# A change to a kernel

A Trainium2 kernel in raw Bass. Each change is traced through the code before it is run; then its result is given, and at the end why.

## The inputs

From the reference program:

~~~python
D_MODEL = 1024
BATCH = 1
SEQ = 2048
DEPTH = 1
D_MIX = D_MODEL
D_A = D_MIX // 4
D_B = D_MIX // 4
D_C = D_MIX // 2
A_HEADS = 4
A_HEAD_DIM = D_A // A_HEADS
SGU_CHUNK = 128
CONV_WIDTH = 31
C_HEADS = 4
C_HEAD_DIM = D_C // C_HEADS
HGRN_CHUNK = 64
LN_EPS = 1e-5
DEEPNORM_ALPHA = (2 * DEPTH) ** 0.25
DEEPNORM_BETA = (8 * DEPTH) ** -0.25
SPLIT_SIZES = (D_A, D_A, D_A, D_B, D_B, D_B, D_C, D_C, D_C, D_C)
D_IN = 3 * D_A + 3 * D_B + 4 * D_C
_first_inputs = first_inputs
_narrow_inputs = first_inputs
D_MIX_2 = D_MODEL
POOL_WINDOWS = (2, 4, 8, 16)
N_POOL_GROUPS = len(POOL_WINDOWS)
POOL_WIDTH = D_MIX_2 // 4
POOL_GROUP = POOL_WIDTH // N_POOL_GROUPS
DIFF_WIDTH = D_MIX_2 // 2
DIFF_HEAD_DIM = 64
DIFF_HEADS = DIFF_WIDTH // (2 * DIFF_HEAD_DIM)
SB_WIDTH = D_MIX_2 - POOL_WIDTH - DIFF_WIDTH
SB_HEAD_DIM = 64
SB_HEADS = SB_WIDTH // SB_HEAD_DIM
D_IN_2 = POOL_WIDTH + 3 * DIFF_WIDTH + 3 * SB_WIDTH
D_FF = -(-(8 * D_MODEL) // (3 * 256)) * 256
Q_BLOCK = 128
def setup_inputs(seed=0):
    out = dict(first_inputs(seed))
    for name, value in second_inputs(seed + 1).items():
        if name != "x":
            out[name + "_2"] = value
    return out
def setup_inputs(seed=0):
    import zlib
    import numpy as np
    out = dict(_drawn_inputs(seed))
    spreads = {}
    factors = {'lam_q2_2': 64.0, 'lam_k2_2': 64.0}
    for name, (base, spread) in spreads.items():
        noise = np.random.default_rng([zlib.crc32(name.encode()), seed]).standard_normal(out[name].shape)
        drawn = base * np.exp(spread * noise) if base else spread * noise
        out[name] = __import__('jax').numpy.asarray(drawn.astype(out[name].dtype))
    for name, factor in factors.items():
        out[name] = (out[name] * factor).astype(out[name].dtype)
    return out
~~~

## The kernel

This version passes the check below. Parts that the changes do not touch are left out, as marked.

~~~python
from contextlib import ExitStack
import concourse.bass as bass
from concourse import mybir
import numpy as np
ACT = mybir.ActivationFunctionType
ALU = mybir.AluOpType
AX = mybir.AxisListType
F32 = mybir.dt.float32
F32R = mybir.dt.float32r
BF16 = mybir.dt.bfloat16
I32 = mybir.dt.int32
S, D, T, F = 2048, 1024, 1024, 2816
NT = T // 128
ALPHA = 2.0 ** 0.25
# ... lines 15 to 29 left out
class Done:
    __slots__ = ("q", "fn", "waits", "used", "val", "dma")
    @property
    def sem(self):
        return self.dma[0] if self.dma else self.q.sem
# ... lines 35 to 44 left out
class Queue:
    def __init__(self, sem):
        self.sem, self.ops = sem, []
    def __call__(self, fn, *waits):
        o = Done()
        o.q, o.fn, o.waits, o.used, o.val, o.dma = self, fn, list(flat(waits)), False, 0, None
# ... lines 51 to 65 left out
    def emit(self, e):
        seen = {}
        for o in self.ops:
# ... lines 69 to 80 left out
            if o.dma:
                ins.then_inc(o.dma[0], 16)
            elif o.used:
                ins.then_inc(self.sem, 1)
class Slot:
    def __init__(self, ap=None, sem=None):
        self.ap, self.free, self.sem, self.n = ap, [], sem, 0
def take(slot):
    while slot.free is None:
        yield "blocked"
    w, slot.free = slot.free, None
    return w
def grab(slot):
# ... lines 94 to 100 stand in the diff
    PE, ACTQ, DVE, POOL, SP = (Queue(sem(n)) for n in ("s_pe", "s_act", "s_dve", "s_pool", "s_sp"))
    C0 = 1152
    off = C0
    R0 = C0 + 10240
    small = {}
    def const(name, shape, dt=F32):
        nonlocal off
        n = int(np.prod(shape)) * (2 if dt == BF16 else 4)
        small[name] = sb(name, shape, off, dt)
        off += -(-n // 32) * 32
        return small[name]
# ... lines 112 to 122 left out
    OML = const("oml", [4])
    DG = const("dg", [1])
    MHALF = const("mhalf", [1])
    NLAM = const("nlam", [1])
    ST1 = const("st1", [8, 6])
# ... lines 128 to 137 stand in the diff
    IDF = pc("ident")
    RING = 3
    RH = sb("ring_hi", [RING, 1024], R0, F32R)
    RL = sb("ring_lo", [RING, 1024], R0 + 12288, F32R)
    RAW = sb("ring_raw", [3, 1024], R0 + 24576)
    A0 = R0 + 36864
    B0 = A0 + 65536
    W0 = B0 + 65536
# ... lines 146 to 161 left out
    CT = sb("ct", [8, 256], B0 + 32768 + 20480)
# ... lines 163 to 166 left out
    XR = sb("xres", [8, 1024], W0)
    HT = sb("htmp", [1024], W0 + 32768)
    REP = [sb(f"rep{i}", [1024], W0 + 36864 + 4096 * i) for i in range(3)]
    SH = [sb(f"sh{i}", [1024], A0 + 8192 + 8192 * i, F32R) for i in range(3)]
    SL = [sb(f"sl{i}", [1024], A0 + 12288 + 8192 * i, F32R) for i in range(3)]
    VST = sb("vst", [2, 8, 128], A0 + 40960)
# ... lines 173 to 193 stand in the diff
    FG = sb("fg", [1024], W0 + 45056)
    TMPC = sb("tmpc", [256], W0)
    LAMT = sb("lamt", [4, 64], W0 + 1024)
    ROWT = sb("rowt", [768], W0 + 2048)
    ONES = sb("ones", [128], W0 + 8192)
    RW = sb("rw", [512], W0 + 9216)
    LJ = sb("lj", [64], W0 + 12288)
    SM = sb("sm", [32], W0 + 13312)
    PSALL = ctx.enter_context(nc.psum_tensor("ps", [128, 4096], F32))
    PS = [PSALL[:, 512 * i:512 * i + 512] for i in range(8)]
    BK = [Slot(PS[i]) for i in range(8)]
    x1s = nc.dram_tensor("x1_scr", [16, 128, 1024], F32, kind="Internal").ap()
    ksc = nc.dram_tensor("k_scr", [6, 2, 128, 2048], F32, kind="Internal").ap()
    qsc = nc.dram_tensor("q_scr", [6, 2, 128, 1024], F32, kind="Internal").ap()
    vsc = nc.dram_tensor("v_scr", [6, 128, 16, 128], F32, kind="Internal").ap()
    dsems = {}
    def dma(q, key, dst, src, *waits):
        if key not in dsems:
            dsems[key] = [sem("d_" + key), 0, None]
        d = dsems[key]
        o = q(lambda e: e.dma_start(dst, src), d[2], *waits)
        d[1] += 16
        o.dma = (d[0], d[1])
        d[2] = o
        return o
    def fence():
        return [q.last() for q in (PE, ACTQ, DVE, POOL) if q.last()] + [d[2] for d in dsems.values()]
# ... lines 221 to 223 left out
    tt = lambda q, o, a, b, op, *w: q(lambda e: e.tensor_tensor(o, a, b, op=op), *w)
    ts = lambda q, o, a, s1, s2, op0, op1, *w: (
        q(lambda e: e.tensor_scalar(o, a, s1, s2, op0=op0, op1=op1), *w) if op1 is not None
        else q(lambda e: e.tensor_scalar(o, a, s1, None, op0=op0), *w))
    stt = lambda o, a, s, b, op0, op1, *w, **kw: DVE(
        lambda e: e.scalar_tensor_tensor(o, a, s, b, op0=op0, op1=op1, **kw), *w)
    mm = lambda o, l, r, start, stop, *w: PE(lambda e: e.matmul(o, l, r, start=start, stop=stop), *w)
    tr = lambda o, i, *w: PE(lambda e: e.transpose(o, i, IDF[0:i.shape[0], 0:i.shape[0]]), *w)
    def split(src, hi, lo, he, le, *waits):
        if he == "pool":
            a = ts(POOL, hi, src, 1.0, 0.0, ALU.mult, ALU.add, *waits)
        elif he == "act":
            a = copy(hi, src, *waits)
        else:
            a = ts(DVE, hi, src, 1.0, 0.0, ALU.mult, ALU.add, *waits)
        b = tt(POOL if le == "pool" else DVE, lo, src, f32(hi), ALU.subtract, a, *waits)
        return [a, b]
    def products(o, pairs, *waits):
        n = len(pairs)
        for i, (ah, al, bh, bl, w) in enumerate(pairs):
            mm(o, ah, bh, i == 0, False, w, *(waits if i == 0 else ()))
# ... lines 245 to 247 left out
    def rsqrt(o, a, mul, eps, *waits):
        n = a.shape[1]
        t = ts(POOL, o, a, mul, eps, ALU.mult, ALU.add, *waits)
        return tt(POOL, o, o, MHALF[:, 0:1].to_broadcast([128, n]), ALU.pow, t)
    jobs, where = [], {}
    def job(name, src, dst=None, gate=None, eng=("pool", "pool")):
        where[name] = len(jobs)
        jobs.append(dict(src=src, dst=dst, gate=gate, eng=eng, done=None, slot=None))
# ... lines 256 to 281 left out
        src = raw[n % 3].ap
# ... lines 283 to 291 left out
    def get(name, ahead=2):
        n = where[name]
        while ptr["split"] <= n:
            if not split_next():
                yield "blocked"
        while ptr["split"] < min(len(jobs), n + ahead + 1):
            if not split_next():
                break
        return jobs[n]
    gates = {}
    gate = lambda name: (lambda: gates.get(name))
    for hf in range(2):
# ... lines 304 to 307 left out
        nb = 0
# ... lines 309 to 318 left out
        for k in range(8):
            job(f"wo1{hf}{k}", wo1[k], (AH[:, k, :], AL[:, k, :]), gate(f"wo1{hf}"),
                ("act", "dve") if k % 2 else ("pool", "pool"))
        nb = 0
        for name in ORDER2:
            for p in range(2 if name[1] == "v" else 1):
# ... lines 325 to 339 stand in the diff
    t_lam = dma(ACTQ, "lam", LAMT[:, :, :], lam.rearrange("p (h t) -> p h t", h=4))
    t_row = dma(ACTQ, "row", ROWT[0:1, :], rows)
    POOL(lambda e: e.memset(MHALF[:, :], -0.5))
    t_one = POOL(lambda e: e.memset(ONES[:, :], 1.0))
    POOL(lambda e: e.memset(CH[:, :, :], 0.0))
# ... lines 345 to 363 left out
    t_nlam = ts(DVE, NLAM[:, :], SM[:, 28:29], 0.2, -1.0, ALU.add, ALU.mult, t)
# ... lines 365 to 373 left out
    BK[7].free, BK[6].free = [t], [t_b2]
    setup = [t_par, t_init, t_wt, t_idb, t_mc, t_ms, t_dg, t_lb, t_nlam, t_b2, t_one]
    setup_w = fence()
    def run(*threads):
        live = [[g, w] for g, w in threads]
        idle = 0
        while live:
            moved = False
            for it in list(live):
                for _ in range(it[1]):
                    try:
                        if next(it[0]) == "blocked":
                            break
                        moved = True
                    except StopIteration:
                        live.remove(it)
# ... lines 390 to 395 stand in the diff
        dense = [0, 1, 2]
        nd = [0]
        ev = {}
# ... lines 399 to 404 stand in the diff
        yfree = list(wfree)
        def bank(lst=dense, n=nd):
            b = lst[n[0] % len(lst)]
            n[0] += 1
            w = yield from take(BK[b])
            return b, w
        def feature(name):
            blk = yield from get(f"w1{hf}{name}0")
            wh, wl = blk["hl"]
            for c in range(2):
                b, w = yield from bank()
                xs = []
# ... lines 417 to 428 left out
        def pair(name, dst, func, w0):
# ... lines 430 to 432 left out
            for tp in range(4):
                b, w = yield from bank()
                for s in range(2):
                    ti = 2 * tp + s
                    tc_ = slice(128 * ti, 128 * ti + 128)
                    xs = []
# ... lines 439 to 455 left out
        def evac1(name, c, b, t):
            cs = slice(512 * c, 512 * c + 512)
            kind, i = name[:-1], int(name[-1])
# ... lines 459 to 487 left out
            ev.setdefault(name, []).append(e)
            return
            yield
        def dense1():
            for name in ORDER1:
                if name in ("i0", "i1"):
                    i = int(name[1])
                    w = yield from take(ibuf[i])
                    yield from pair(name, IB[i], ACT.Copy, w)
                elif name == "av0":
                    w = yield from take(ibuf[0])
# ... lines 499 to 505 left out
        def hgrn():
            stl_free, sct_free, kt_free, tb_free, kb_free, sb_free = [], [], [], [], [], []
            if True:
                z1 = POOL(lambda e: e.memset(STL[:, :, :], 0.0), wfree)
                z2 = POOL(lambda e: e.memset(SCT[:, :, :], 0.0), wfree)
                stl_free, sct_free = [z1], [z2]
                kt_free = tb_free = kb_free = sb_free = list(wfree)
            for h in range(4):
                fb, qb, gb = FB[h % 2], QB[h % 2], GB[h % 2]
                ib, ic = IB[h // 2], 128 * (h % 2)
                yield from until(f"f{h}")
                yield from until(f"q{h}")
                t_f = ts(DVE, fb[:, :], fb[:, :], OML[:, h:h + 1], LB[:, h:h + 1], ALU.mult, ALU.add, ev[f"f{h}"])
                t_k = ts(DVE, KB[:, :], fb[:, :], -1.0, 1.0, ALU.mult, ALU.add, t_f, kb_free)
                rdy = [t_k] + ev[f"q{h}"]
                tl, tn = fb[:, :], 1024
# ... lines 522 to 624 left out
                sq = []
# ... lines 626 to 628 left out
                r = DVE(lambda e: e.tensor_reduce(SS[:, 0:8], KT[:, :, :], axis=AX.X, op=ALU.add), sq, ydone.get("ss"))
# ... lines 630 to 652 left out
                while w is None:
                    yield "blocked"
                    w = ydone.get("conv")
                for g in range(2):
                    cs = slice(512 * g, 512 * g + 512)
                    ydone[4 + h, g] = split(TB[:, cs], BH[:, 4 + h, cs], BL[:, 4 + h, cs], "pool", "dve", yt[g], w)
                tb_free = ydone[4 + h, 0] + ydone[4 + h, 1]
                yield
            ydone["hgrn"] = [t_o, r, kt_free, tb_free, sb_free, stl_free, sct_free]
        def level(c, qb, tl, tn, to, t, upd, tb_free):
            n = 1024 // (2 * c)
# ... lines 664 to 673 left out
        def conv():
# ... lines 675 to 677 left out
            hs = []
            for i in range(2):
                hs.append(ts(POOL, HC[i][:, 0:30], CH[:, i, :], 1.0, 0.0, ALU.mult, ALU.add, t_init, yfree))
            last = [None, None]
            for j in range(31):
                for i in range(2):
                    src = HC[i][:, j:j + 1024]
                    w = pc("conv_w", 31 * i + j, 1)
                    if j == 0:
                        last[i] = ts(DVE, ACC[i][:, :], src, w, pc("conv_b", i, 1), ALU.mult, ALU.add,
# ... lines 688 to 707 left out
            bs = [DVE(lambda e, n=n: e.bn_stats(ST1[:, n, :], CT[:, n, :]), cts[n // 2]) for n in range(8)]
            bs = [DVE(lambda e, n=n: e.bn_aggr(ST2[:, n, :], ST1[:, n, :]), bs[n]) for n in range(8)]
# ... lines 710 to 731 left out
            ydone["conv"] = [accf, t, hist, cy_free, cs_free]
        def sgu():
            while "st" not in ydone:
                yield "blocked"
            yield from until("av0", 4)
            va = IB[0]
            bs = [DVE(lambda e, n=n: e.bn_stats(ST1[:, n, :], va[:, n, :]), ev["av0"][n // 2], ydone["st"])
                  for n in range(8)]
            bs = [DVE(lambda e, n=n: e.bn_aggr(ST2[:, n, :], ST1[:, n, :]), bs[n]) for n in range(8)]
            r = rsqrt(RS[:, 8:16], ST2[:, :, 1], 1.0, 1e-5, bs)
            nr = [ts(DVE, va[:, n, :], va[:, n, :], ST2[:, n, 0:1], RS[:, 8 + n:9 + n], ALU.subtract, ALU.mult,
                     r, bs[n]) for n in range(8)]
# ... lines 744 to 768 left out
            ydone["sgu"] = fence()
        return [(dense1(), 1), (hgrn(), 1), (conv(), 1), (sgu(), 1)]
    spill, kspill, vspill = {}, {}, {}
    def project(hf, which, OH, OL, ready, start, hT, xdone, after_a, after_b):
# ... lines 773 to 779 stand in the diff
            gr = [dma(ACTQ, "rep0", REP2[:, :], rep[3], wfree)]
# ... lines 781 to 787 stand in the diff
        hrow = {}
        def stage_a(t):
            tc_ = slice(128 * t, 128 * t + 128)
            es = []
            for n in range(2):
                b = 2 * (t % 2) + n
                w = yield from take(BK[b])
                ns = slice(512 * n, 512 * n + 512)
                pr = []
                for k in range(8):
                    j = yield from get(f"wo{which}{hf}{k}", 0)
# ... lines 799 to 815 stand in the diff
                a = stt(x, x, ST2[:, t, 0:1], REP[0][:, :], ALU.subtract, ALU.mult, a, es, gr[0])
                a = stt(s.ap[:, :], x, RS[:, t:t + 1], REP[1][:, :], ALU.mult, ALU.add, a, r, gr[1], w)
                spill[hf, t] = dma(ACTQ, f"spill{t}", x1s[8 * hf + t], s.ap[:, :], a)
# ... lines 819 to 832 left out
        def stage_b(t):
            tc_ = slice(128 * t, 128 * t + 128)
# ... lines 835 to 837 left out
            for n in range(2):
# ... lines 839 to 843 left out
                ks = slice(4 * n, 4 * n + 4)
# ... lines 845 to 863 left out
    def second(hf, hT, started, env):
        dense, nd = [0, 1, 2, 3], [0]
        ev = {}
        stage = [Slot((SH[i], SL[i])) for i in range(3)]
        vst, px, ns = Slot(), Slot(), [0]
# ... lines 869 to 924 left out
        def pair(name):
# ... lines 926 to 929 left out
            for tp in range(4):
                h = yield from hw((2 * tp, 2 * tp + 1))
                b, w = yield from bank()
                for s in range(2):
                    ti = 2 * tp + s
                    tc_ = slice(128 * ti, 128 * ti + 128)
# ... lines 936 to 953 left out
        def dense2():
# ... lines 955 to 962 left out
                    yield from feature([name])
# ... lines 964 to 969 stand in the diff
        def pool():
            for j in range(2):
# ... lines 972 to 978 left out
                if j == 0:
                    t4 = tt(DVE, b[64:128, 0:1036], a[64:128, 0:1036], a[64:128, 2:1038], ALU.add, t2, pw)
                    o0, o1, w0, w1_ = 14, 12, 2, 4
                    td = [t2, t4]
                else:
# ... lines 984 to 986 left out
                    o0, o1, w0, w1_ = 8, 0, 8, 16
# ... lines 988 to 1001 left out
                for c in range(2):
# ... lines 1003 to 1011 left out
                    env["mix"][j, c] = [m, l_]
                    yield
                px.free = [t, ph] + parts[0][3] + parts[1][3]
            env["pool"] = True
# ... lines 1016 to 1024 stand in the diff
            ubuf[0].free = list(env["o1"])
            for u in range(6):
                while len(env.get(("sp", u), [])) < 2 or (hf, u) not in vspill:
# ... lines 1028 to 1045 stand in the diff
                for hh in range(1 if unit[0] == "d" else 2):
                    steps.append(dict(u=u, kind=unit[0], mt=int(unit[1]) + (2 if unit[0] == "d" else 6), i=i, hh=hh,
                                      n=8 * hf + i + 1, x=len(steps), last=i == 7 and (unit[0] == "d" or hh == 1)))
# ... lines 1049 to 1129 stand in the diff
                m = min(4, n - 4 * g)
                b, si = 4 + cnt["t"] % 2, cnt["t"] % 4
                cnt["t"] += 1
                w = grab(BK[b])
                for k in range(m):
# ... lines 1135 to 1148 stand in the diff
                if g == 0:
                    got["b"] = 6 + cnt["o"] % 2
                    cnt["o"] += 1
                    got["w"] = grab(BK[got["b"]])
                b = got["b"]
                for k in range(m):
                    kk = 4 * g + k
                    p = mm(PS[b][:, vz], ATS[si][:, 128 * k:128 * k + 128], V[:, kk, vz], kk == 0, kk == n - 1,
                           e, loaded[u], got["w"])
                used["ats", si] = p
                if g == ng - 1:
# ... lines 1160 to 1174 stand in the diff
                    norm(st, fd)
            out_ = [lambda: tr_(0)]
# ... lines 1177 to 1180 left out
        def norm(st, fd):
            u, x = st["u"], st["u"] % 2
# ... lines 1183 to 1191 stand in the diff
                for g in range(2):
                    b = 6 + cnt["o"] % 2
                    cnt["o"] += 1
# ... lines 1195 to 1205 left out
        def attend():
            while "dense2" not in env:
                yield "blocked"
            fd = list(env["dense2"])
# ... lines 1210 to 1222 stand in the diff
                flips = list(tail)
                tail.clear()
                order = [((k + 0.0) / len(A), 0, f) for k, f in enumerate(A)]
                order += [((k + 0.5) / len(B), 1, f) for k, f in enumerate(B)]
                if mid and mid["kind"] == "d":
                    order.append((-0.1, 2, lambda: exps(mid, 1, fd)))
                    order.append((0.3, 2, lambda: exps(mid, 0, fd)))
                    order.append((0.8, 2, lambda: combine(mid, fd)))
                elif mid:
                    order.append((-0.1, 2, lambda: stick(mid)))
                for _, _, f in sorted(order, key=lambda o: o[:2]):
                    f()
                    yield
                for f in flips:
                    f()
                    yield
# ... lines 1239 to 1248 stand in the diff
        atm = [Slot(AT[i]) for i in range(2)]
        aslot = [Slot() for _ in range(2)]
        for s in sil + atm + aslot:
            s.free = None
        nn = [0]
        xacc = {}
        fin = {}
        def after_a(p):
            gates[f"wd{hf}0"] = gates[f"wd{hf}1"] = [p]
            for s in sil + atm:
                s.free = [p]
        def after_b():
            f = fence()
            for s in aslot:
                s.free = list(f)
            for t in range(8):
# ... lines 1265 to 1270 stand in the diff
            for m in range(2):
                for c in range(2):
                    cs = slice(512 * c, 512 * c + 512)
# ... lines 1274 to 1306 left out
        def down(g):
# ... lines 1308 to 1313 left out
            for t in range(8):
                tc_ = slice(128 * t, 128 * t + 128)
                for n in range(2):
                    b = 4 + (2 * t + n) % 4
                    w = yield from take(BK[b])
                    ns = slice(512 * n, 512 * n + 512)
# ... lines 1320 to 1329 stand in the diff
                if g == 10:
                    last(t)
                if t % 2:
                    yield
# ... lines 1334 to 1340 stand in the diff
            fin["j"] = a
            r = rsqrt(RS[:, t:t + 1], SS[:, t:t + 1], 1.0 / D, 1e-6, a)
            a = stt(x, x, RS[:, t:t + 1], FG[:, :], ALU.mult, ALU.mult, r, a, fin["fg"], xacc[t])
            dma(SP, f"out{t}", out[hf * T + 128 * t:hf * T + 128 * t + 128, :], x, a)
        def ups():
            for g in range(11):
                yield from up(g)
        def downs():
# ... lines 1349 to 1354 stand in the diff
    for hf in range(2):
        ydone, hT1, hT2, xd1, xd2 = {}, {}, {}, {}, {}
        env = {"mix": {}}
# ... lines 1358 to 1365 left out
        def start1():
            if "sgu" not in ydone or "conv" not in ydone or not full(ydone):
# ... lines 1368 to 1373 stand in the diff
                return None
            return env["attn"]
        def a1(p):
# ... lines 1377 to 1382 stand in the diff
        fth, a2, b2 = ffn(hf, hT2, xd2, env)
# ... lines 1384 to 1389 stand in the diff
        q.number()
    with ctx, nc.Block() as block:
        block.tensor(PE.emit)
        block.scalar(ACTQ.emit)
# ... lines 1394 to 1406 left out
def layout(i):
# ... lines 1408 to 1412 left out
    a["w1"] = tiles(f(i["w_in"])[0], ORDER1, COL1, ("i0", "i1", "av0"))
    a["wo1"] = np.ascontiguousarray(f(i["w_out"])[0].reshape(8, 128, 1024))
    a["w2"] = tiles(f(i["w_in_2"])[0], ORDER2, COL2, ("sv0", "dv0", "dv1"))
# ... lines 1416 to 1422 left out
    col = lambda v, n: f(v).reshape(n, 128).T
# ... lines 1424 to 1436 left out
    cnt = np.zeros((128, 2, 16), np.float32)
# ... lines 1438 to 1451 left out
    a["sgu_t"] = np.ascontiguousarray(f(i["sgu_w"])[0].transpose(2, 0, 1).reshape(128, 512))
    a["lam"] = np.ascontiguousarray(np.broadcast_to(np.concatenate(
        [f(i[n])[0] for n in ("lam_q1_2", "lam_k1_2", "lam_q2_2", "lam_k2_2")])[None], (128, 256)))
    q, k = np.arange(128)[:, None], np.arange(128)[None, :]
# ... lines 1456 to 1461 stand in the diff
    from concourse.bass_utils import run_bass_kernel_spmd
    nc = bacc.Bacc("TRN2", target_bir_lowering=False, num_devices=1, dynamic_dma_scratch_size=1024)
    arrays = layout(inputs)
    args = [nc.dram_tensor(n, arrays[n].shape, mybir.dt.from_np(arrays[n].dtype), kind="ExternalInput").ap()
# ... lines 1466 to 1470 left out
~~~

## The check

Each version is built for the chip and then run in the instruction-level simulator with its race detector on. The run must end, and the outputs must be finite and agree with the reference within bounds. A version can fail by a data race, a semaphore race, a deadlock, NaN or inf, wrong values, a read of memory that it has not written, or a refusal by the build. The simulator fills memory that was never written with NaN and refuses most reads of bytes that still belong to an earlier tile.

## Change 1, to the kernel above

~~~diff
--- before.py
+++ after.py
@@ -94,7 +94,7 @@
     assert slot.free is not None
     w, slot.free = slot.free, None
     return w
-def build(nc, xt, xr, w1, wo1, w2, wo2, wgu, wd, rep, par, sgu_t, lam, masks, rows, out):
+def build(nc, xt, xr, w1, wo1, w2, wo2, wgu, wd, rep, par, sgu_t, lam, masks, rows, out, dbg=None):
     ctx = ExitStack()
     sem = lambda name: ctx.enter_context(nc.semaphore(name))
     sb = lambda name, shape, off, dt=F32: nc.alloc_sbuf_tensor_at(name, [128] + shape, dt, offset=off)
@@ -128,10 +128,10 @@
     ST2 = const("st2", [8, 2])
     RS = const("rs", [16])
     SS = const("ss", [16])
-    NB = const("nb", [3, 2, 2])
-    NBM = const("nbm", [3, 2])
-    LS = const("ls", [3, 2])
-    RLS = const("rls", [3, 4])
+    NB = const("nb", [4, 2, 2])
+    NBM = const("nbm", [4, 2])
+    LS = const("ls", [4, 2])
+    RLS = const("rls", [4, 4])
     US = const("us", [2, 16])
     UR = const("ur", [2, 16])
     assert off <= R0, off
@@ -173,21 +173,21 @@
     PX = [sb(f"px{i}", [1039], A0 + 49152 + 4160 * i) for i in range(3)]
     UB = (W0, B0)
     UK = [sb(f"uk{i}", [2, 2048], UB[i], F32R) for i in range(2)]
-    UQ = [sb(f"uq{i}", [2, 2, 1024], UB[i] + 16384, F32R) for i in range(2)]
-    UV = [sb(f"uv{i}", [16, 128], UB[i] + 32768) for i in range(2)]
-    ROWA = [sb(f"rowa{i}", [2048], B0 + 40960 + 8192 * i) for i in range(3)]
-    ROWB = [sb(f"rowb{i}", [2048], R0 + 8192 * i) for i in range(2)]
-    ORAW = [sb(f"oraw{i}", [8, 128], R0 + 16384 + 4096 * i) for i in range(2)]
-    ATS = [sb(f"ats{i}", [512], W0 + 40960 + 2048 * i) for i in range(4)]
-    WO = [(sb("wo_h0", [5, 1024], W0, F32R), sb("wo_l0", [5, 1024], W0 + 20480, F32R)),
-          (sb("wo_h1", [3, 1024], B0 + 40960, F32R), sb("wo_l1", [3, 1024], B0 + 53248, F32R))]
-    XR2 = sb("xres2", [8, 1024], B0)
-    HT2 = [sb(f"ht2{i}", [1024], (B0 + 32768, B0 + 36864, W0 + 45056)[i]) for i in range(3)]
-    REP2 = sb("rep2x", [1024], W0 + 40960)
-    AFH = sb("af_hi", [4, 1024], B0 + 32768, F32R)
-    AFL = sb("af_lo", [4, 1024], B0 + 49152, F32R)
-    WDH = sb("wd_hi", [4, 1024], W0, F32R)
-    WDL = sb("wd_lo", [4, 1024], W0 + 16384, F32R)
+    UV = [sb(f"uv{i}", [16, 128], UB[i] + 16384) for i in range(2)]
+    UQ = [sb(f"uq{i}", [2, 2, 512], (W0 + 24576, R0)[i], F32R) for i in range(2)]
+    ROWA = [sb(f"rowa{i}", [2048], B0 + 24576 + 8192 * i) for i in range(4)]
+    ROWB = [sb(f"rowb{i}", [2048], (B0 + 57344, W0 + 32768, W0 + 40960)[i]) for i in range(3)]
+    ORAW = [sb(f"oraw{i}", [8, 128], R0 + 8192 + 4096 * i) for i in range(2)]
+    ATS = [sb(f"ats{i}", [512], R0 + 16384 + 2048 * i) for i in range(4)]
+    WO = [(sb("wo_h0", [3, 1024], W0, F32R), sb("wo_l0", [3, 1024], W0 + 12288, F32R)),
+          (sb("wo_h1", [5, 1024], B0 + 24576, F32R), sb("wo_l1", [5, 1024], B0 + 45056, F32R))]
+    XR2 = [sb(f"xres2{t}", [1024], B0 + 4096 * t if t < 6 else W0 + 4096 * t) for t in range(8)]
+    HT2 = [sb(f"ht2{i}", [1024], W0 + 32768 + 4096 * i) for i in range(3)]
+    REP2 = sb("rep2x", [1024], W0 + 45056)
+    AFH = sb("af_hi", [4, 1024], B0 + 24576, F32R)
+    AFL = sb("af_lo", [4, 1024], B0 + 40960, F32R)
+    WD = [(sb(f"wd_hi{i}", [1024], (W0 + 8192 * i, B0 + 57344)[i == 3], F32R),
+           sb(f"wd_lo{i}", [1024], (W0 + 8192 * i, B0 + 57344)[i == 3] + 4096, F32R)) for i in range(4)]
     SIL = [sb(f"sil{i}", [512], W0 + 32768 + 2048 * i) for i in range(2)]
     AT = [sb(f"at{i}", [512], W0 + 36864 + 2048 * i) for i in range(2)]
     JUNK = sb("junk", [1024], W0 + 40960)
@@ -325,15 +325,15 @@
                 job(f"w2{hf}{name}{p}", w2[nb])
                 nb += 1
         for k in range(8):
-            part, kk = (0, k) if k < 5 else (1, k - 5)
+            part, kk = (0, k) if k < 3 else (1, k - 3)
             job(f"wo2{hf}{k}", wo2[k], (WO[part][0][:, kk, :], WO[part][1][:, kk, :]), gate(f"wo2{hf}{part}"),
-                ("act", "dve") if part else ("pool", "pool"))
+                ("act", "dve") if k % 2 else ("pool", "pool"))
         for g in range(11):
             for m in range(4):
                 job(f"gu{hf}{g}{m}", wgu[4 * g + m])
             for m in range(2):
                 s = 2 * (g % 2) + m
-                job(f"wd{hf}{g}{m}", wd[2 * g + m], (WDH[:, s, :], WDL[:, s, :]), gate(f"wd{hf}{g}"))
+                job(f"wd{hf}{g}{m}", wd[2 * g + m], (WD[s][0][:, :], WD[s][1][:, :]), gate(f"wd{hf}{g}"))
     t_par = dma(ACTQ, "par", PT[:, :], par)
     t_sgu = dma(ACTQ, "sgu", WT[:, :, :], sgu_t.rearrange("p (h t) -> p h t", h=4))
     t_msk = dma(ACTQ, "msk", TMPC[:, :], masks)
@@ -390,6 +390,12 @@
                         moved = True
                         break
             idle = 0 if moved else idle + 1
+            if idle >= 40:
+                for g, _ in live:
+                    while g is not None and getattr(g, "gi_frame", None):
+                        print(g.gi_code.co_name, g.gi_frame.f_lineno, end=" > ")
+                        g = g.gi_yieldfrom
+                    print()
             assert idle < 40, "threads wait for each other"
     def first(hf, wbuf, wfree, ydone):
         X = {(c, kp): f"x{hf}{c}{kp}" for c in range(2) for kp in range(4)}
@@ -399,6 +405,8 @@
         fbuf, qbuf, gbuf = ([Slot() for _ in range(2)] for _ in range(3))
         ibuf = [Slot(), Slot()]
         for s in fbuf + qbuf + gbuf + ibuf:
+            s.free = list(wfree)
+        for s in [fbuf[0], qbuf[0]] + ibuf:
             s.free = list(wbuf)
         gts = Slot()
         gts.free = list(wfree)
@@ -773,7 +781,7 @@
         while start() is None:
             yield "blocked"
         wfree = start()
-        X = XR if which == 1 else XR2
+        X = [XR[:, t, :] for t in range(8)] if which == 1 else [x[:, :] for x in XR2]
         if which == 1:
             gr = [dma(ACTQ, f"rep{i}", REP[i][:, :], rep[i], wfree) for i in range(3)]
         else:
@@ -781,7 +789,7 @@
         rl = {}
         for t in range(8):
             src = xr[hf * T + 128 * t:hf * T + 128 * t + 128, :] if which == 1 else x1s[8 * hf + t]
-            rl[t] = dma(ACTQ, f"res{t}", X[:, t, :], src, wfree, spill.get((hf, t)))
+            rl[t] = dma(ACTQ, f"res{t}", X[t], src, wfree, spill.get((hf, t)))
         ht = [Slot(HT)] if which == 1 else [Slot(h) for h in HT2]
         for s in ht:
             s.free = list(wfree)
@@ -799,17 +807,17 @@
                     wh, wl = j["hl"]
                     pr.append((OH[:, k, tc_], OL[:, k, tc_], wh[:, ns], wl[:, ns], [j["done"], ready[k, t // 4]]))
                 p = products(PS[b][:, :], pr, w)
-                e = stt(X[:, t, ns], X[:, t, ns], ALPHA if which == 1 else 1.0, PS[b][:, :], ALU.mult, ALU.add,
+                e = stt(X[t][:, ns], X[t][:, ns], ALPHA if which == 1 else 1.0, PS[b][:, :], ALU.mult, ALU.add,
                         p, rl[t])
                 BK[b].free = [e]
                 es.append(e)
                 yield
-            x = X[:, t, :]
+            x = X[t]
             s = ht[t % len(ht)]
             w = yield from take(s)
             if which == 1:
                 i = 2 * (t % 4)
-                bs = [DVE(lambda e_, n=n: e_.bn_stats(ST1[:, i + n, :], X[:, t, 512 * n:512 * n + 512]),
+                bs = [DVE(lambda e_, n=n: e_.bn_stats(ST1[:, i + n, :], X[t][:, 512 * n:512 * n + 512]),
                           es[n], hrow.get(t - 4), wfree) for n in range(2)]
                 a = DVE(lambda e_: e_.bn_aggr(ST2[:, t, :], ST1[:, i:i + 2, :].rearrange("p a b -> p (a b)")), bs, wfree)
                 r = rsqrt(RS[:, t:t + 1], ST2[:, t, 1:2], 1.0, 1e-5, a, wfree)
@@ -964,6 +972,7 @@
             while "pool" not in env:
                 yield "blocked"
             env["dense2"] = fence()
+            MARKS.append(("D2", hf, len(PE.ops)))
         def until(key, n=2):
             while len(ev.get(key, [])) < n:
                 yield "blocked"
@@ -1016,9 +1025,10 @@
         return [(dense2(), 1), (pool(), 1)]
     def attention(hf, env):
         ntile = 8 * hf + 8
-        ubuf = [Slot(), Slot()]
-        ubuf[0].free = ubuf[1].free = None
-        loaded = {}
+        ubuf, uqs = [Slot(), Slot()], [Slot(), Slot()]
+        for x in ubuf + uqs:
+            x.free = None
+        loaded, qloaded = {}, {}
         def loader():
             while "o1" not in env:
                 yield "blocked"
@@ -1028,18 +1038,27 @@
                     yield "blocked"
                 x = u % 2
                 w = yield from take(ubuf[x])
-                sp = [env["sp", u], vspill[hf, u]] + [kspill.get((0, u, "k")), vspill.get((0, u))]
-                d = [dma(SP, f"uk{x}", f32(UK[x][:, :, 0:128 * ntile]),
-                         ksc[u, :, :, 0:128 * ntile].rearrange("r p c -> p r c"), w, sp)]
-                for r in range(2):
-                    for z in (0, 64):
-                        d.append(dma(SP, f"uq{x}{r}{z}", f32(UQ[x][z:z + 64, r, :, :]),
-                                     qsc[u, :, 64 * r:64 * r + 64, :].rearrange("h p c -> p h c"), w, sp))
-                d.append(dma(SP, f"uv{x}", UV[x][:, 0:ntile, :], vsc[u, :, 0:ntile, :], w, sp))
-                loaded[u] = d
+                sp = [env["sp", u], vspill[hf, u], kspill.get((0, u, "k")), vspill.get((0, u))]
+                loaded[u] = [dma(SP, f"uk{x}", f32(UK[x][:, :, 0:128 * ntile]),
+                                 ksc[u, :, :, 0:128 * ntile].rearrange("r p c -> p r c"), w, sp),
+                             dma(SP, f"uv{x}", UV[x][:, 0:ntile, :], vsc[u, :, 0:ntile, :], w, sp)]
                 yield
+        def qloader():
+            while "o1" not in env:
+                yield "blocked"
+            uqs[0].free = list(env["o1"])
+            for u in range(6):
+                for c in range(2):
+                    while len(env.get(("sp", u), [])) < 2:
+                        yield "blocked"
+                    w = yield from take(uqs[c])
+                    qloaded[u, c] = [
+                        dma(SP, f"uq{c}{r}{z}", f32(UQ[c][z:z + 64, r, :, :]),
+                            qsc[u, :, 64 * r:64 * r + 64, 512 * c:512 * c + 512].rearrange("h p c -> p h c"),
+                            w, env["sp", u]) for r in range(2) for z in (0, 64)]
+                    yield
         cnt = {"s": 0, "t": 0, "o": 0}
-        rowa, rowb = [None] * 3, [None] * 2
+        rowa, rowb = [None] * 4, [None] * 3
         steps = []
         for u, unit in enumerate(UNITS):
             for i in range(8):
@@ -1049,81 +1068,86 @@
         used = {}
         tail = []
         def qk(st, r, b):
-            n, K, Q = st["n"], UK[st["u"] % 2], UQ[st["u"] % 2]
+            n, K, Q = st["n"], UK[st["u"] % 2], UQ[st["i"] // 4]
             wd_ = min(8, n - 8 * b) * 128
             j = 2 * (cnt["s"] % 2)
             cnt["s"] += 1
             w = grab(BK[j]) + grab(BK[j + 1])
-            qs = slice(128 * st["i"], 128 * st["i"] + 128)
+            qs = slice(128 * (st["i"] % 4), 128 * (st["i"] % 4) + 128)
+            ld = [loaded[st["u"]], qloaded[st["u"], st["i"] // 4]]
             for c in range(0, wd_, 512):
                 ww = min(512, wd_ - c)
                 o = PSALL[:, 512 * j + c:512 * j + c + ww]
                 ks = slice(1024 * b + c, 1024 * b + c + ww)
                 end = 8 * b + (c + ww) // 128 == n
-                mm(o, Q[:, r, 0, qs], K[:, r, ks], True, False, w, loaded[st["u"]])
+                mm(o, Q[:, r, 0, qs], K[:, r, ks], True, False, w, ld)
                 t = mm(o, Q[:, r, 1, qs], K[:, r, ks], False, not end)
                 if end:
                     t = mm(o[:, ww - 128:ww], IDB[:, :], (MC if st["kind"] == "d" else MS)[:, :], False, True,
                            t_idb, t_mc, t_ms)
+            if b == -(-n // 8) - 1 and st["i"] % 4 == 3 and (r == 0 if st["kind"] == "d" else r == 1):
+                uqs[st["i"] // 4].free = [t]
             return t, PSALL[:, 512 * j:512 * j + wd_], slice(1024 * b, 1024 * b + wd_), j
         def score_units(st, fd):
             n, x = st["n"], st["x"]
             nblk = -(-n // 8)
-            ra, rb = ROWA[x % 3], ROWB[x % 2]
-            p = x % 3
+            ra, rb = ROWA[x % 4], ROWB[x % 3]
+            p = x % 4
             st["ev"] = {0: [], 1: []}
             if st["kind"] == "s":
                 def unit(b):
                     t, src, sl, j = qk(st, st["hh"], b)
-                    e1 = act(ra[:, sl], src, ACT.Sigmoid, t, rowa[x % 3], fd, scale=0.125)
-                    e2 = act(rb[:, sl], src, ACT.Sigmoid, t, rowb[x % 2], fd, scale=-0.125)
+                    e1 = act(ra[:, sl], src, ACT.Sigmoid, t, rowa[x % 4], fd, scale=0.125)
+                    e2 = act(rb[:, sl], src, ACT.Sigmoid, t, rowb[x % 3], fd, scale=-0.125)
                     BK[j].free, BK[j + 1].free = [e2], [e2]
                     st["ev"][0].append(e1)
                     st["ev"][1].append(e2)
                 return [lambda b=b: unit(b) for b in range(nblk)]
             def unit(r, b):
                 t, src, sl, j = qk(st, r, b)
-                row, rf = ((ra, rowa[x % 3]), (rb, rowb[x % 2]))[r]
+                row, rf = ((ra, rowa[x % 4]), (rb, rowb[x % 3]))[r]
                 e = DVE(lambda e_: e_.tensor_scalar(row[:, sl], src, -0.125, None, op0=ALU.mult, op1=ALU.min,
-                                                    accum_out=NB[:, p, r, b:b + 1]), t, rf, fd, used.get(x - 3))
+                                                    accum_out=NB[:, p, r, b:b + 1]), t, rf, fd, used.get(x - 4))
                 BK[j].free, BK[j + 1].free = [e], [e]
                 st["ev"][r].append(e)
                 if b == nblk - 1:
                     st["nb", r] = NB[:, p, r, 0:1]
                     if nblk > 1:
                         m = DVE(lambda e_: e_.tensor_reduce(NBM[:, p, r:r + 1], NB[:, p, r, 0:nblk], axis=AX.X,
-                                                            op=ALU.min), st["ev"][r], used.get(x - 3), fd)
+                                                            op=ALU.min), st["ev"][r], used.get(x - 4), fd)
                         st["nb", r] = NBM[:, p, r:r + 1]
                         st["ev"][r].append(m)
             return [lambda r=r, b=b: unit(r, b) for r in (1, 0) for b in range(nblk)]
         def exps(st, r, fd):
             x, L = st["x"], 128 * st["n"]
-            row = (ROWA[x % 3], ROWB[x % 2])[r]
-            st["ex", r] = act(row[:, 0:L], row[:, 0:L], ACT.Exp, st["ev"][r], used.get(x - 3), fd, scale=-1.0,
-                              bias=st["nb", r], accum_out=LS[:, x % 3, r:r + 1])
+            row = (ROWA[x % 4], ROWB[x % 3])[r]
+            st["ex", r] = act(row[:, 0:L], row[:, 0:L], ACT.Exp, st["ev"][r], used.get(x - 4), fd, scale=-1.0,
+                              bias=st["nb", r], accum_out=LS[:, x % 4, r:r + 1])
         def combine(st, fd):
             x, L = st["x"], 128 * st["n"]
-            ra, rb = ROWA[x % 3][:, 0:L], ROWB[x % 2][:, 0:L]
-            p = x % 3
+            ra, rb = ROWA[x % 4][:, 0:L], ROWB[x % 3][:, 0:L]
+            p = x % 4
             ex = [st["ex", 0], st["ex", 1]]
-            t_rl = DVE(lambda e: e.reciprocal(RLS[:, p, 0:2], LS[:, p, 0:2]), ex, used.get(x - 3), fd)
-            t_c = ts(DVE, RLS[:, p, 2:3], LS[:, p, 0:1], RLS[:, p, 1:2], NLAM[:, 0:1], ALU.mult, ALU.mult, t_rl, t_nlam)
-            t_a = stt(ra, rb, RLS[:, p, 2:3], ra, ALU.mult, ALU.add, t_c, ex)
-            rowb[x % 2] = [t_a]
+            t_rl = DVE(lambda e: e.reciprocal(RLS[:, p, 0:2], LS[:, p, 0:2]), ex, used.get(x - 4), fd)
+            t_c = ts(POOL, RLS[:, p, 2:3], LS[:, p, 0:1], RLS[:, p, 1:2], NLAM[:, 0:1], ALU.mult, ALU.mult, t_rl, t_nlam,
+                     used.get(x - 4), fd)
+            t_s = ts(POOL, rb, rb, RLS[:, p, 2:3], 0.0, ALU.mult, ALU.add, t_c, ex)
+            t_a = tt(POOL, ra, ra, rb, ALU.add, t_s, ex)
+            rowb[x % 3] = [t_a]
             st["a"], st["rl"] = t_a, t_rl
         def stick(st):
             x, L = st["x"], 128 * st["n"]
-            ra, rb = ROWA[x % 3], ROWB[x % 2]
+            ra, rb = ROWA[x % 4], ROWB[x % 3]
             g = rb[:, 0:L][:, ::-1]
             sc = DVE(lambda e: e.tensor_tensor_scan(g, g, g, 1.0, op0=ALU.mult, op1=ALU.bypass), st["ev"][1])
             t_a = tt(POOL, ra[:, 0:L - 1], ra[:, 0:L - 1], rb[:, 1:L], ALU.mult, sc, st["ev"][0])
-            rowb[x % 2] = [t_a]
+            rowb[x % 3] = [t_a]
             st["a"], st["rl"] = t_a, None
         def value_units(st, fd):
             n, x, u, i = st["n"], st["x"], st["u"], st["i"]
             V = UV[u % 2]
             vz = slice(0, 128) if st["kind"] == "d" else slice(64 * st["hh"], 64 * st["hh"] + 64)
-            row = ROWA[x % 3]
+            row = ROWA[x % 4]
             ng = -(-n // 4)
             got = {}
             def tr_(g):
@@ -1135,14 +1159,14 @@
                     kk = 4 * g + k
                     t = tr(PS[b][:, 128 * k:128 * k + 128], row[:, 128 * kk:128 * kk + 128], w, st["a"])
                 o, src = ATS[si][:, 0:128 * m], PS[b][:, 0:128 * m]
-                if st["kind"] == "d":
+                if st["kind"] == "d" and g % 2:
                     e = copy(o, src, t, used.get(("ats", si)), fd)
                 else:
                     e = ts(DVE, o, src, 1.0, None, ALU.mult, None, t, used.get(("ats", si)), fd)
                 BK[b].free = [e]
                 got[g] = e, si
                 if g == ng - 1:
-                    rowa[x % 3] = [t]
+                    rowa[x % 4] = [t]
             def av(g):
                 m = min(4, n - 4 * g)
                 e, si = got[g]
@@ -1160,15 +1184,13 @@
                     done(p, b)
             def done(p, b):
                 orw = ORAW[u % 2]
-                rl = RLS[:, x % 3, 0:1] if st["kind"] == "d" else 1.0
+                rl = RLS[:, x % 4, 0:1] if st["kind"] == "d" else 1.0
                 c1 = copy(orw[:, i, vz], PS[b][:, vz], p, st["rl"], used.get(("oraw", u % 2)), fd, scale=rl)
-                col = i if st["kind"] == "d" else 2 * i + st["hh"]
-                c2 = act(PS[b][:, slice(256 + vz.start, 256 + vz.stop)], orw[:, i, vz], ACT.Square, c1,
-                         used.get(("us", u % 2)), fd, accum_out=US[:, u % 2, col:col + 1])
-                BK[b].free = [c2]
+                BK[b].free = [c1]
                 used[x] = c1
-                used.setdefault(("ss", u), []).append([c1, c2])
+                used.setdefault(("ss", u), []).append(c1)
                 if st["last"]:
+                    MARKS.append((f"  u{u}", hf, len(PE.ops)))
                     ubuf[u % 2].free = [p]
                     if u == 4:
                         gates[f"wo2{hf}0"] = [p]
@@ -1183,9 +1205,21 @@
             m = 8 if st["kind"] == "d" else 16
             w = 128 // (m // 8)
             o = ORAW[x][:, :, :].rearrange("p n (a b) -> p (n a) b", b=w)
-            r = rsqrt(UR[:, x, 0:m], US[:, x, 0:m], 1.0 / w, 1e-6, used["ss", u], used.get(("ur", x)), fd)
+            sq = []
+            for g in range(2):
+                si = cnt["t"] % 4
+                cnt["t"] += 1
+                c2 = act(ATS[si][:, :], ORAW[x][:, 4 * g:4 * g + 4, :].rearrange("p n v -> p (n v)"), ACT.Square,
+                         used["ss", u], used.get(("ats", si)), fd)
+                k = m // 2
+                c3 = DVE(lambda e, si=si, k=k, g=g: e.tensor_reduce(
+                    US[:, x, k * g:k * g + k], ATS[si][:, :].rearrange("p (n b) -> p n b", b=w), axis=AX.X, op=ALU.add),
+                    c2, used.get(("us", x)), fd)
+                used["ats", si] = c3
+                sq.append(c3)
+            r = rsqrt(UR[:, x, 0:m], US[:, x, 0:m], 1.0 / w, 1e-6, sq, used.get(("ur", x)), fd)
             used["us", x] = r
-            r = tt(POOL, o, o, UR[:, x, 0:m].unsqueeze(2).to_broadcast([128, m, w]), ALU.mult, r, used["ss", u])
+            r = tt(POOL, o, o, UR[:, x, 0:m].unsqueeze(2).to_broadcast([128, m, w]), ALU.mult, r, used["ss", u], sq)
             used["ur", x] = r
             g_ = DG[:, 0:1] if st["kind"] == "d" else pc("sb_g")
             def flip():
@@ -1210,13 +1244,14 @@
             for s in ring:
                 fd += yield from take(s)
             ubuf[1].free = list(env["dense2"])
+            uqs[1].free = list(fd)
             N = len(steps)
-            for x in range(N + 2):
+            for x in range(N + 3):
                 st = steps[x] if x < N else None
                 mid = steps[x - 1] if 0 < x <= N else None
-                old = steps[x - 2] if x > 1 else None
+                old = steps[x - 3] if x > 2 else None
                 if st:
-                    while st["u"] not in loaded:
+                    while st["u"] not in loaded or (st["u"], st["i"] // 4) not in qloaded:
                         yield "blocked"
                 A = score_units(st, fd) if st else []
                 B = value_units(old, fd) if old else []
@@ -1239,10 +1274,11 @@
             for f in tail:
                 f()
             env["attn"] = fence()
+            MARKS.append(("AT", hf, len(PE.ops)))
             gates[f"wo2{hf}1"] = env["attn"]
             for s in ring:
                 s.free = list(env["attn"])
-        return [(loader(), 1), (attend(), 1)]
+        return [(loader(), 1), (qloader(), 1), (attend(), 1)]
     def ffn(hf, hT, xdone, env):
         ag = {}
         sil = [Slot(SIL[i]) for i in range(2)]
@@ -1265,6 +1301,7 @@
                 xacc[t] = [[xdone[t]], [xdone[t]]]
             fin["fg"] = dma(SP, "fg", FG[:, :], rep[4], f)
             fin["f"] = f
+            MARKS.append(("O2", hf, len(PE.ops)))
         def up(g):
             toks = {}
             aw = None
@@ -1320,10 +1357,10 @@
                     pr = []
                     for m in range(2):
                         k = 2 * (g % 2) + m
-                        pr.append((AFH[:, k, tc_], AFL[:, k, tc_], WDH[:, k, ns], WDL[:, k, ns],
+                        pr.append((AFH[:, k, tc_], AFL[:, k, tc_], WD[k][0][:, ns], WD[k][1][:, ns],
                                    [ag[g][m, t // 4], bl[m]["done"]]))
                     p = products(PS[b][:, :], pr, w)
-                    xs = XR2[:, t, ns]
+                    xs = XR2[t][:, ns]
                     e = tt(DVE, xs, xs, PS[b][:, :], ALU.add, p, xacc[t][n])
                     xacc[t][n] = [e]
                     BK[b].free = [e]
@@ -1334,7 +1371,7 @@
             aslot[g % 2].free = [p]
             gates[f"wd{hf}{g + 2}"] = [p]
         def last(t):
-            x = XR2[:, t, :]
+            x = XR2[t][:, :]
             if t == 0:
                 env["w_end"] = fence()
             a = act(JUNK[:, :], x, ACT.Square, xacc[t], fin.get("j"), fin["f"], accum_out=SS[:, t:t + 1])
@@ -1349,6 +1386,7 @@
             for g in range(11):
                 yield from down(g)
             env["w_end"] = env["w_end"] + [PE.last()]
+            MARKS.append(("FF", hf, len(PE.ops)))
         return [(ups(), 1), (downs(), 1)], after_a, after_b
     gates["x0"] = []
     wbuf = setup_w
@@ -1368,6 +1406,7 @@
                 return None
             if "start1" not in env:
                 env["start1"] = fence()
+                MARKS.append(("I1", hf, len(PE.ops)))
             return env["start1"]
         def start2():
             if "attn" not in env or not full(env["mix"]):
@@ -1377,6 +1416,7 @@
             env["a1"] = p
         def b1():
             env["o1"] = fence()
+            MARKS.append(("O1", hf, len(PE.ops)))
         p1 = project(hf, 1, BH, BL, ydone, start1, hT1, xd1, a1, b1)
         th2 = second(hf, hT1, lambda: "a1" in env, env)
         th3 = attention(hf, env)
@@ -1384,6 +1424,8 @@
         p2 = project(hf, 2, AH, AL, env["mix"], start2, hT2, xd2, a2, b2)
         run(*ths, (p1, 1), *th2, *th3, (p2, 1), *fth)
         wbuf = env["w_end"]
+    if dbg and dbg[0] != "out":
+        pass
     SP(None, [d[2] for d in dsems.values()])
     queues = (PE, ACTQ, DVE, POOL, SP)
     for q in queues:
@@ -1456,6 +1498,7 @@
     a["masks"] = np.concatenate([np.where(k > q, -BIG, 0), np.where(k >= q, -BIG, 0)], 1).astype(np.float32)
     a["rows"] = np.ascontiguousarray(np.concatenate([f(i["sgu_ln_b"])[0], f(i["sgu_b"])[0].reshape(512)])[None])
     return a
+MARKS = []
 NAMES = ["xt", "xr", "w1", "wo1", "w2", "wo2", "wgu", "wd", "rep", "par", "sgu_t", "lam", "masks", "rows"]
 def kernel(**inputs):
     import concourse.bacc as bacc
~~~

### Trace

1. Hunks in order.
- `build` gains an unused `dbg=None`.
- NB, NBM, LS and RLS go from depth 3 to 4.
- UV, UQ, ROWA, ROWB, ORAW, ATS, WO, XR2, HT2, REP2, AFH, AFL and WD move in SBUF. UQ is cut to 512 columns.
- wo2 jobs split 3/5 over WO instead of 5/3, with engines by parity. wd jobs use the list `WD`.
- `run` prints stuck threads.
- `first` frees some slots with `wfree`, others with `wbuf`.
- `project` indexes a list X.
- `MARKS.append` calls appear.
- attention gets a separate `qloader` and row depths 4 and 3. `combine` goes to POOL, the values lag by three steps, and the squares move from `done` to `norm`.
- down and last use `WD[k]` and `XR2[t]`.

2. Constants. NB grows from 48 to 64 bytes, NBM from 24 to 32, RLS from 48 to 64, and LS from 24 to 32. With `off += -(-n // 32) * 32` the padded sizes are 64, 32, 64 and 32 both before and after. R0 stays clear.

3. Attention map, in bytes.
- W0: UK0 0..16384, UV0 ..24576, UQ0 (2·2·512·4 = 8192) ..32768, ROWB1 ..40960, ROWB2 ..49152.
- B0: UK1 0..16384, UV1 ..24576, ROWA0-3 ..57344, ROWB0 ..65536.
- R0: UQ1 0..8192, ORAW ..16384, ATS ..24576, then RAW from 24576.
Nothing overlaps within the phase. W0+49152 is 228480, under 229376, and FG already ended there.

4. Who may still own those bytes? UK0, UV0 and UQ0 wait on `env["o1"]`, the fence at project 1's end. UK1 and UV1 wait on `env["dense2"]`. UQ1, ORAW and ATS lie in the ring: UQ1 has `uqs[1].free = list(fd)`, set after `fd += yield from take(s)`, and the others carry `fd`. The rows pass `fd` to their first writers.

5. UQ reuse. Chunk c is `i // 4`. Does the release come at the last reader? For "d", units run `for r in (1, 0)`, so r == 0 at the final block of i = 3 is last. For "s", hh = 1 follows hh = 0, and `qk(st, st["hh"], b)` gives r = 1. The condition fits both. The Trainium skill, page "TensorE: Matmul & The Clock Gate", says matmuls start and complete in program order, so `[t]` covers the earlier reads. Each chunk has four DMAs on keys `uq{c}{r}{z}`, eight keys as before, and `d[2]` chains increments on each.

6. Does the build block? attend waits for both `loaded` and `(u, i//4)` in `qloaded`. At u = 1, i = 0 the slot uqs[0] was released at u = 0, i = 3, long before. uqs[1] is released by i = 7's qk, and u = 1 needs it only at i = 4. ubuf[0] returns when u = 0's last value step runs, three steps into u = 1; it is wanted for u = 2. `range(N + 3)` drains the last step.

7. Row depths. At iteration x: score x, finish x−1, values x−3. ROWA[x%4] was last read by step x−4, whose `rowa` is set at iteration x−1. ROWB[x%3] belonged to x−3, whose `rowb` is set at iteration x−2. `used.get(x - 4)` is set at iteration x−1. For x = 4 that is `used[0]`, written at iteration 3. RLS[x%4] is read by `done` at x+3 and rewritten by combine(x+4) at x+5. Every token exists when it is asked for.

8. `combine` on POOL: t_c takes RLS and NLAM as fp32 pointer scalars; all operands are in SBUF, so no PSUM rule is touched. t_s scales rb in place, t_a waits t_s, and `rowb` is t_a. t_c carries `used.get(x - 4)` and t_rl. No wait is missing.

9. `done` drops the Square; BK is freed by c1, the only remaining PSUM reader. In `norm`, each c2 writes an ATS slot of 4·128 = 512 columns. Could a live transposed tile be there? `norm` runs after the last av of the step, when every tr_ has its av and `used["ats", si] = p`. c2 waits that token, c3 waits c2, and the slot is then c3. For "d", k = 4 and w = 128; for "s", k = 8 and w = 64, giving US columns 0..7 and 8..15 in order 2i+hh. The rsqrt waits `sq`, and the in-place multiply waits c2 through `sq`.

10. WO part 0 covers W0 0..24576, exactly UK0 and UV0. Its gate is the last av of u == 4, the last even unit; that unit's qk came earlier on PE. UQ0 is still live for u = 5 but lies outside. Part 1 covers B0 24576..65536, gated by `env["attn"]`. Closed.

11. Project 2: XR2[0..5] at B0 0..24576, XR2[6..7] at W0 24576..32768, HT2 at W0 32768..45056, REP2 45056..49152. All wait on the attn fence, and none meets WO.

12. FFN: WD[0..2] at W0 0..24576 and WD[3] at B0 57344 sit on WO bytes, gated by after_a's p. AFH/AFL, B0 24576..57344, wait on aslot from `after_b`. JUNK (HT2[2]) and FG (REP2) wait on `fin["f"]` or `f`. These close.

13. SIL spans W0 32768..36864, which is now HT2[0]; AT spans 36864..40960, which is HT2[1]. Formerly HT2 lay in bytes released only by `after_b`. Now `after_a` gives `s.free = [p]`, while t = 6 uses HT2[0] and t = 7 HT2[1], and stage_b still transposes them. Is the SIL or AT write ordered after those transposes? The token p alone does not say so. If the `up` products are issued on PE behind the transposes, PE's in-order completion closes it, since Silu waits its product. The stage interleave and the body of `up` are left out, so the issue order cannot be fixed. This is the open place.

14. Second half: `first` now gives FB[1], QB[1] and the gbuf slots `wfree`, and leaves the rest on `wbuf`. `w_end` is taken at last(0), while XR2[6..7] in W0 are live later, so the split matches the move. The addresses of those buffers are left out. `PE.last()` in `w_end` covers the WD reads.

15. `MARKS` is a module list, defined before `kernel` calls `build`. `X[t]` is an AP in both branches, and the slices `X[t][:, ns]` are 512 wide. `WD[s][0][:, :]` has 1024 columns, as the jobs need.

16. Weighing: depths, gates and new operands close on printed lines. The riskiest new access is the SIL/AT write over HT2; the closure, if any, is only the product wait together with PE order. If it fails, it is a data race at the start of the FFN. The printed lines do not establish that ordering failure, so a pass is the likelier forecast, with a data race as the main alternative.

Verdict before the run: it passes the check (chance of passing: 62 in 100).

### Result

The version failed with a data race.

~~~text
RaceCondition: Single-core race (core 0)
WRITE(sil0_164) without proper synchronization with prior op READ(ht20_150) which is PE instruction #5922, but this WRITE is only synchronized with PE instructions through #5921.
Prior Instruction I-6717 :  PE Matmult wait:S[s_dve]>=725 out=[dt.float32@ps_set+2048:[[4096, 128], [1, 128]]] in=[dt.float32@par_49_set+306:[[690, 128], [1, 128]], dt.float32@ht20_150_set:[[1024, 128], [1, 128]]] start_tensor_calc=True stop_tensor_calc=True is_transpose=True tile_size=(128, 128) tile_position=(0, 0) 
Current Instruction I-22649 : ACT Activation out=[dt.float32@sil0_164_set:[[512, 128], [1, 512]]] in=[dt.float32@ps_set:[[4096, 128], [1, 512]], 0, 1, 0] func=ActivationFunctionType.Silu  update:S[s_act]++1
~~~

## Trying a fix

Step 13 found it: `sil0_164` (Silu, I-22649) overwrites `ht20_150`, still read by the PE transpose I-6717, #5922, while the sync reaches #5921. The SIL and AT slots need a token behind all transposes, which the fence in `after_b` supplies.

~~~diff
--- before.py
+++ after.py
@@ -1292,9 +1292,7 @@
         def after_a(p):
             gates[f"wd{hf}0"] = gates[f"wd{hf}1"] = [p]
-            for s in sil + atm:
-                s.free = [p]
         def after_b():
             f = fence()
-            for s in aslot:
+            for s in sil + atm + aslot:
                 s.free = list(f)
             for t in range(8):
~~~

The fence waits for the last PE instruction traced before `after_b`, hence for the transposes of HT2[0] and HT2[1]. The new risk is `up` blocking at its SIL slot with a PSUM bank held; `aslot` already blocks it until `after_b`, and the transpose named uses bank 4, so a deadlock is unlikely. A larger risk is a hidden second race, most likely where the next half reuses W0 while XR2[6] and XR2[7] are still live. Chance of passing: 71 in 100.

The patched version passed the check.

The race named by the message is gone, and the check showed no second fault; the patched version was not run on a chip. The patch cures the fault, but `fence()` also waits for ACT, DVE, POOL and every DMA key, and, taken in `after_b`, it makes the Silu and AT writes give up their overlap with stage_b. The forecast says that `aslot` already blocks `up` until `after_b`. The message shows otherwise for the first part of `up`: the Silu is ordered only through PE #5921, so the product that it reads had been issued before transpose #5922. Whether `aslot` blocks `up` later rests on its left-out body. That `after_b` is called behind the last transpose also rests on left-out lines, those of `project`; the passing run agrees with it.

## Why change 1 failed

In this kernel, a slot's token, or another wait of the new writer, must cover every earlier access to the bytes beneath it. Before the change SIL and AT lay on `wo_l0` (`W0 + 20480` to 40960), read by stage_a products, so p sufficed. The rule comes from the code and the message. A chip would be at risk too: the Trainium skill's overview says engines synchronise only through semaphores and unsynchronised access to the same memory is a real hazard.

The trace in hindsight. Step 13 reached the right place, and saw that "The token p alone does not say so." It then leaned on the possibility that "the `up` products are issued on PE behind the transposes", and step 16 turned that unproved order into a forecast of a pass. The message shows the opposite order for at least one product.

Printed lines pointed that way. `up` runs `for c in range(2)` over 512-column slices, and `run(*ths, (p1, 1), *th2, *th3, (p2, 1), *fth)` interleaves its thread with project 2, so a product for the first tiles need not follow the transposes of the last ones. The only release printed for the SIL and AT slots was p, and the move had changed which readers p had to cover. In the patched version both wait for the fence in `after_b`. The byte map and the depth counts in steps 2, 3, 7, 10 and 11 recount correctly.

To carry over. When a relayout puts a buffer on new bytes, list every access to the tile that uses those bytes earlier in the new layout, and check that the slot's release token or another wait covers them all. A wait of the new writer on a matmul covers them only if that matmul is shown to be ordered after them, by PE order for accesses on PE or by a wait for accesses on another engine.
